# A change to a kernel

A Trainium2 kernel in Tile. Each change is traced through the code before it is run; then its result is given, and at the end why.

## The inputs

From the reference program:

~~~python
D_MODEL = 1024
BATCH = 1
SEQ = 512
DEPTH = 2
HEAD_DIM = 64
BLOCK_Q = 128
NORM_EPS = 1e-6
MLA_HEADS = 8
MLA_Q_RANK = 256
MLA_KV_RANK = 128
MLA_NOPE = 64
MLA_ROPE = 32
MLA_V = 64
ROPE_BASE = 10000.0
DIFF_HEADS = 4
DIFF_QK = 64
DIFF_V = 2 * DIFF_QK
DIL_CONFIGS = ((128, 1), (512, 4), (2048, 16))
DIL_GROUPS = len(DIL_CONFIGS)
DIL_HEADS_PER_GROUP = 4
SB_HEADS = 4
D_FF = 2816
CONV_WIDTH = 3
EVEN_SPLITS = (MLA_Q_RANK, MLA_KV_RANK, MLA_ROPE,
               DIFF_HEADS * 2 * DIFF_QK, DIFF_HEADS * 2 * DIFF_QK, DIFF_HEADS * DIFF_V)
EVEN_IN = sum(EVEN_SPLITS)
EVEN_OUT = MLA_HEADS * MLA_V + DIFF_HEADS * DIFF_V
DIL_QKV = DIL_GROUPS * DIL_HEADS_PER_GROUP * HEAD_DIM
SB_QKV = SB_HEADS * HEAD_DIM
ODD_SPLITS = (DIL_QKV, DIL_QKV, DIL_QKV, SB_QKV, SB_QKV, SB_QKV)
ODD_IN = sum(ODD_SPLITS)
ODD_OUT = DIL_HEADS_PER_GROUP * HEAD_DIM + SB_QKV
N_EVEN = (DEPTH + 1) // 2
N_ODD = DEPTH // 2
kernel_name = "hybrid_mla_diff_dilated_stickbreak_convffn"
def setup_inputs(seed: int = 0) -> dict:
    key = jax.random.key(seed)
    ks = iter(jax.random.split(key, 32))
    def nrm(shape, scale):
        return jax.random.normal(next(ks), shape, jnp.float32) * scale
    def gain(shape):
        return 1.0 + nrm(shape, 0.05)
    D = D_MODEL
    return {
        "x": nrm((BATCH, SEQ, D), 1.0),
        "ev_pre_g": gain((N_EVEN, D)),
        "ev_w_in": nrm((N_EVEN, D, EVEN_IN), D ** -0.5),
        "ev_cq_g": gain((N_EVEN, MLA_Q_RANK)),
        "ev_w_uq": nrm((N_EVEN, MLA_Q_RANK, MLA_HEADS * (MLA_NOPE + MLA_ROPE)), MLA_Q_RANK ** -0.5),
        "ev_ckv_g": gain((N_EVEN, MLA_KV_RANK)),
        "ev_w_ukv": nrm((N_EVEN, MLA_KV_RANK, MLA_HEADS * (MLA_NOPE + MLA_V)), MLA_KV_RANK ** -0.5),
        "ev_lam_q1": nrm((N_EVEN, DIFF_QK), 0.1),
        "ev_lam_k1": nrm((N_EVEN, DIFF_QK), 0.1),
        "ev_lam_q2": nrm((N_EVEN, DIFF_QK), 0.1),
        "ev_lam_k2": nrm((N_EVEN, DIFF_QK), 0.1),
        "ev_subln_g": gain((N_EVEN, DIFF_V)),
        "ev_w_out": nrm((N_EVEN, EVEN_OUT, D), EVEN_OUT ** -0.5),
        "ev_post_g": gain((N_EVEN, D)),
        "od_pre_g": gain((N_ODD, D)),
        "od_w_in": nrm((N_ODD, D, ODD_IN), D ** -0.5),
        "od_w_out": nrm((N_ODD, ODD_OUT, D), ODD_OUT ** -0.5),
        "od_post_g": gain((N_ODD, D)),
        "ffn_pre_g": gain((DEPTH, D)),
        "ffn_w_up": nrm((DEPTH, D, 2 * D_FF), D ** -0.5),
        "ffn_conv_w": nrm((DEPTH, CONV_WIDTH, 2 * D_FF), CONV_WIDTH ** -0.5),
        "ffn_conv_b": nrm((DEPTH, 2 * D_FF), 0.01),
        "ffn_w_down": nrm((DEPTH, D_FF, D), D_FF ** -0.5),
        "ffn_post_g": gain((DEPTH, D)),
    }
def setup_inputs(seed=0):
    import zlib
    import numpy as np
    out = dict(_drawn_inputs(seed))
    spreads = {}
    factors = {'ev_cq_g': 7.048,
     'ev_ckv_g': 3.572,
     'ev_lam_q2': 15.49,
     'ev_lam_k2': 56.303,
     'ffn_conv_b': 4.863,
     'ev_lam_q1': 8.0,
     'ev_lam_k1': 8.0,
     'ev_subln_g': 4.455}
    for name, (base, spread) in spreads.items():
        noise = np.random.default_rng([zlib.crc32(name.encode()), seed]).standard_normal(out[name].shape)
        drawn = base * np.exp(spread * noise) if base else spread * noise
        out[name] = __import__('jax').numpy.asarray(drawn.astype(out[name].dtype))
    for name, factor in factors.items():
        out[name] = (out[name] * factor).astype(out[name].dtype)
    return out
~~~

## The kernel

This version passes the check below. Parts that the changes do not touch are left out, as marked.

~~~python
import math
from contextlib import ExitStack
import numpy as np
import concourse.bass as bass
import concourse.tile as tile
from concourse import mybir
F32 = mybir.dt.float32
F32R = mybir.dt.float32r
BF16 = mybir.dt.bfloat16
AF = mybir.ActivationFunctionType
ALU = mybir.AluOpType
PSUM = bass.MemoryType.PSUM
SYNC = mybir.DependencyInfo(mybir.DependencyClass.Sync, mybir.DependencyReason.DATA)
P = 128
S = 512
D = 1024
NT = S // P
KD = D // P
EPS = 1e-6
BIG = 1e30
FF = 2816
NF = FF // P
HF = NF // 2
LAM_INIT = 0.8 - 0.6 * math.exp(0.0)
WARM = 16
TURN = 4
ORDER = (3, 2, 1, 0)
# ... lines 28 to 30 left out
class Weights:
    def __init__(self, nc, pool, units, depth, raw_pool=None):
        self.nc, self.pool, self.units, self.depth = nc, pool, units, depth
        self.raw_pool = raw_pool or pool
        self.raws, self.made, self.pos = [], [], 0
    def load(self):
        src, w = self.units[len(self.raws)]
        raw = self.raw_pool.tile([P, 1024], F32, tag="wraw", name="wraw", bufs=3)
        self.nc.sync.dma_start(raw[:, :w], src)
        self.raws.append(raw)
# ... lines 41 to 53 left out
    def pair(self):
        return (self.pool.tile([P, 1024], F32R, tag="wh", name="wh"),
                self.pool.tile([P, 1024], F32R, tag="wl", name="wl"))
    def split(self, h, l, raw, w):
        self.nc.scalar.copy(h[:, :w], raw[:, :w])
        self.nc.vector.tensor_tensor(l[:, :w], raw[:, :w], h[:, :w].bitcast(F32), ALU.subtract)
    def ahead(self, n):
        while len(self.made) < min(len(self.units), n):
            self._emit()
    def next(self):
        self.ahead(self.pos + self.depth)
        r = self.made[self.pos]
        self.made[self.pos] = None
        self.pos += 1
        return r
def trunk(tc, A, out):
    nc = tc.nc
    PE, ACT, DVE, POOL = nc.tensor, nc.scalar, nc.vector, nc.gpsimd
    with ExitStack() as top:
        cst = top.enter_context(tc.tile_pool(name="cst", bufs=1))
        glob = top.enter_context(tc.tile_pool(name="glob", bufs=1))
        wpool = top.enter_context(tc.tile_pool(name="wpool", bufs=5))
        chp = top.enter_context(tc.tile_pool(name="chp", bufs=2))
        gap = top.enter_context(tc.tile_pool(name="gap", bufs=1))
        GAP = 32
        def spacer(pool, w):
            POOL.memset(pool.tile([P, w], F32, tag="spacer", name="spacer", bufs=1)[:, 0:1], 0.0)
        pp = top.enter_context(tc.tile_pool(name="pp", bufs=1, space=PSUM))
        BANKS = {"a": 3, "s": 2, "t": 1, "o": 1, "n": 1}
        def bank(tag, name, *shape):
            t = pp.tile([P, S], F32, tag=tag, name=name, bufs=BANKS[tag])
            if not shape:
                return t[:]
            n = math.prod(shape)
            names = "abc"[:len(shape)]
            return t[:, :n].rearrange(f"p ({' '.join(names)}) -> p {' '.join(names)}",
                                      **dict(zip(names, shape)))
        dpool = top.enter_context(tc.tile_pool(name="dram", bufs=1, space=bass.MemoryType.DRAM))
        tc_dram = [dpool.tile([S, D], F32, tag=f"spill{n}", name=f"spill{n}") for n in range(2)]
        X = [glob.tile([P, D], F32, tag=f"X{i}", name=f"X{i}") for i in range(NT)]
        lead = cst.tile([P, 80], F32, tag="lead", name="lead")
        POOL.memset(lead[:, 0:1], 0.0)
        ident = cst.tile([P, P], F32, tag="ident", name="ident")
        epst = cst.tile([P, 4], F32, tag="epst", name="epst")
        mhalf = cst.tile([P, 4], F32, tag="mhalf", name="mhalf")
        spacer(gap, GAP)
        def load_x(i):
            nc.sync.dma_start(X[i][:], A["x"][i * P:(i + 1) * P, :])
# ... lines 102 to 105 left out
        for _ in range(WARM):
# ... lines 107 to 113 left out
        units = []
# ... lines 115 to 130 left out
        W = Weights(nc, wpool, units, 5)
# ... lines 132 to 135 left out
        def split(h, l, src):
            ACT.copy(h, src)
            DVE.tensor_tensor(l, src, h.bitcast(F32), ALU.subtract)
        def rstd(ms, more=None):
            n = ms.shape[1]
            v = chp.tile([P, 4], F32, tag="rv", name="rv", bufs=4)
            r = chp.tile([P, 4], F32, tag="rr", name="rr", bufs=4)
            POOL.tensor_tensor(v[:, :n], ms, epst[:, :n], ALU.add)
            if more is not None:
                POOL.tensor_tensor(v[:, :n], v[:, :n], more, ALU.add)
            POOL.tensor_tensor(r[:, :n], v[:, :n], mhalf[:, :n], ALU.pow)
            return r
        def mean_square(src):
            w = src.shape[1]
            junk = chp.tile([P, D], BF16, tag="junk", name="junk", bufs=1)
# ... lines 151 to 153 left out
        def new_xnT():
            return (glob.tile([P, KD, S], F32R, tag="xh", name="xh"),
                    glob.tile([P, KD, S], F32R, tag="xl", name="xl"))
# ... lines 157 to 163 left out
        def turned(i, xnT, tags, xn):
            def turn():
                for n, k0 in enumerate((0, 4)):
                    tp = bank(tags[n], "tp", 4, P)
                    for k in range(4):
                        PE.transpose(tp[:, k], xn[:, (k0 + k) * P:(k0 + k + 1) * P], ident[:])
                    d = (slice(None), slice(k0, k0 + 4), slice(i * P, (i + 1) * P))
                    split(xnT[0][d], xnT[1][d], tp)
            return turn
        def part_of(t, ms, n, a, g, between=None, dve_first=False):
# ... lines 174 to 182 left out
            junk = chp.tile([P, D], BF16, tag="junk", name="junk", bufs=1)
# ... lines 184 to 191 left out
        def begin_sum():
            return chp.tile([P, 2], F32, tag="ms", name="ms2", bufs=4)
        def residual(i, parts, g, dst=None, at=None):
            t, ms = at or begin()
            last = 0 if parts[1] is None else 1
# ... lines 197 to 208 left out
        def mm3(o, lh, ll, rh, rl, first, last, more=False):
            PE.matmul(o, lh, rh, start=first, stop=False, skip_group_check=more)
            PE.matmul(o, lh, rl, start=False, stop=False, skip_group_check=more)
            PE.matmul(o, ll, rh, start=False, stop=last, skip_group_check=more)
        def skewed(units, fillers=(), every=1):
            depth = max(len(u) for u in units)
            state = [None] * len(units)
            fillers = list(fillers)
            for step in range(len(units) + depth - 1):
                if fillers and step % every == every - 1:
                    fillers.pop(0)()
                for d in range(depth):
                    n = step - d
                    if 0 <= n < len(units) and d < len(units[n]):
                        state[n] = units[n][d](state[n])
            for f in fillers:
                f()
        def row_product(acc, terms, first, last, halves=(0, 1)):
            for half in halves:
                c = slice(half * S, half * S + S)
                for n, (lh, ll, wh, wl) in enumerate(terms):
                    mm3(acc[half], lh, ll, wh[:, c], wl[:, c], first and n == 0, last and n == len(terms) - 1)
# ... lines 231 to 257 left out
                            t = glob.tile([P, KD, S], F32, tag="xh", name="t2")
# ... lines 259 to 277 left out
        def ffn(layer, xnT, pending, final):
            with ExitStack() as es:
                fp = es.enter_context(tc.tile_pool(name=f"fp{layer}", bufs=1, reuse_waits="tile"))
                sp = es.enter_context(tc.tile_pool(name=f"fs{layer}", bufs=3, reuse_waits="tile"))
# ... lines 282 to 395 left out
                PLAN = {"a": (lambda s: 3 - 2 * s, 0, 0), "b": (lambda s: 5 - s, 0, 1), "c": (lambda s: 2 - 2 * s, 1, 0)}
                def later_product(m, s, n, ws, part=slice(0, S)):
                    at, w, half = PLAN[m]
# ... lines 399 to 423 left out
                nx = None if final else new_xnT()
# ... lines 425 to 464 left out
                for s in range(2):
                    for m in "abc":
# ... lines 467 to 472 left out
                        if len(turns) > 1 and s == 1 and m != "c":
                            turns.pop(0)()
                return nx, turns
        def even():
            with ExitStack() as es:
                ap = es.enter_context(tc.tile_pool(name="ea", bufs=1, reuse_waits="tile"))
                dqk = [ap.tile([P, 2, S], F32, tag=f"dqk{h}", name=f"dqk{h}") for h in range(4)]
                dq, dk = [t[:, 0] for t in dqk], [t[:, 1] for t in dqk]
                dv = ap.tile([P, NT, 512], F32, tag="dv", name="dv")
                oM = (ap.tile([P, 4, S], F32R, tag="omh", name="omh"),
                      ap.tile([P, 4, S], F32R, tag="oml", name="oml"))
                g_pre = gain("ev_pre_g", 0)
                nc.sync.dma_start(ident[:], A["ident"])
                for n, i in enumerate(ORDER[1:]):
                    W.load()
# ... lines 488 to 513 stand in the diff
                    mk = [mp.tile([P, S], F32, tag=f"mk{h}", name=f"mk{h}") for h in range(8)]
                    mv = mp.tile([P, NT, 512], F32, tag="mv", name="mv")
# ... lines 516 to 538 stand in the diff
                        nc.sync.dma_start(rtab[:], A["rope_tok"])
                        nc.sync.dma_start(qtab[:], A["rope_q"])
                        for i in ORDER:
                            t = slice(i * P, (i + 1) * P)
                            a = bank("a", "ac")
                            for k in range(KD):
                                wh, wl = wc[k // 2]
                                c = slice((k % 2) * 416, (k % 2 + 1) * 416)
                                mm3(a[:, :416], xh[:, k, t], xl[:, k, t], wh[:, c], wl[:, c], k == 0, k == KD - 1)
                            rq = mean_square(a[:, 0:256])
                            rk = mean_square(a[:, 256:384])
                            ctok = cp.tile([P, 4, P], F32, tag="ctok", name="ctok", bufs=2)
                            cf = ctok[:].rearrange("p a b -> p (a b)")
                            ra = cp.tile([P, 2, 32], F32, tag="ra", name="ra", bufs=2)
                            DVE.tensor_tensor(ra[:, 0], a[:, 384:416], rtab[:, i, 0], ALU.mult)
                            DVE.tensor_tensor(ra[:, 1, 0:16], a[:, 400:416], rtab[:, i, 1, 0:16], ALU.mult)
                            DVE.tensor_tensor(ra[:, 1, 16:32], a[:, 384:400], rtab[:, i, 1, 16:32], ALU.mult)
                            DVE.tensor_tensor(ctok[:, 3].rearrange("p (a b) -> p a b", a=4),
                                              ra[:, 0:1].to_broadcast([P, 4, 32]),
                                              ra[:, 1:2].to_broadcast([P, 4, 32]), ALU.add)
                            DVE.scalar_tensor_tensor(cf[:, 0:256], a[:, 0:256], rq[:, 0:1], cgain[:, 0:256],
                                                     ALU.mult, ALU.mult)
                            DVE.scalar_tensor_tensor(cf[:, 256:384], a[:, 256:384], rk[:, 0:1], cgain[:, 256:],
                                                     ALU.mult, ALU.mult)
                            tp = bank("tn"[i % 2], "tc", 4, P)
                            for k in range(4):
                                PE.transpose(tp[:, k], ctok[:, k], ident[:])
                            split(cT[0][:, :, t], cT[1][:, :, t], tp[:, 0:3])
# ... lines 567 to 573 stand in the diff
                        for p2 in range(4):
                            for z in range(2):
                                h = 2 * p2 + z
                                acc = bank("a", "auq")
                                for k in range(2):
                                    mm3(acc[:], uq[k][0][:, h * P:(h + 1) * P], uq[k][1][:, h * P:(h + 1) * P],
                                        ch[:, k], cl[:, k], k == 0, k == 1)
                                DVE.tensor_tensor(mq[h][:], acc[:], qtab[:, z], ALU.mult)
                            he, ho = mk[2 * p2], mk[2 * p2 + 1]
                            if p2:
                                DVE.tensor_copy(he[64:128, :], mk[0][64:128, :])
                                DVE.tensor_copy(ho[0:64, :], mk[1][0:64, :])
                            acc = bank("a", "auk")
                            mm3(acc[:], kvh[:, p2 * P:(p2 + 1) * P], kvl[:, p2 * P:(p2 + 1) * P],
                                ch[:, 2], cl[:, 2], True, True)
                            ACT.copy(he[0:64, :], acc[0:64, :])
                            ACT.copy(ho[64:128, :], acc[64:128, :])
                            i = p2
                            t = slice(i * P, (i + 1) * P)
                            acc = bank("a", "auv")
# ... lines 594 to 685 stand in the diff
                W2.depth = 1
                make = W2.pair
                def pair():
                    if len(W2.made) < 2:
# ... lines 690 to 786 stand in the diff
                                    turns.pop(0)()
                                if n:
                                    j, tj = norms.pop()
                                    rj = mean_square(X[j][:])
                        part_of(t, ms, 1, accs[i][1], g_post)
                        r = rstd(ms[:, 0:1], ms[:, 1:2])
                        if n:
# ... lines 794 to 801 stand in the diff
                return nx, [turn_next, turns[1]]
        def odd(xnT, pending):
            xh, xl = xnT
            with ExitStack() as es:
                ap = es.enter_context(tc.tile_pool(name="oa", bufs=1, reuse_waits="tile"))
                cq = [ap.tile([P, S], F32, tag=f"cq{u}", name=f"cq{u}") for u in range(6)]
                ck = [ap.tile([P, S], F32, tag=f"ck{u}", name=f"ck{u}") for u in range(6)]
                cv = ap.tile([P, NT, 256], F32, tag="cv", name="cv")
                cv12 = ap.tile([P, 4, 512], F32, tag="cv12", name="cv12")
                tab12 = ap.tile([P, 2, 4, P], F32, tag="tab12", name="tab12")
                nc.scalar.dma_start(tab12[:], A["dil_tab12"])
# ... lines 813 to 815 left out
                on = ap.tile([P, NT, 4, 66], F32, tag="on", name="on")
                sb = es.enter_context(tc.tile_pool(name="sb", bufs=1, reuse_waits="tile"))
                sq, sk = [[t[:, u] for u in range(2)] for t in (sb.tile([P, 2, S], F32, tag="sq", name="sq"),
                                                                sb.tile([P, 2, S], F32, tag="sk", name="sk"))]
                sv = sb.tile([P, NT, 256], F32, tag="sv", name="sv")
# ... lines 821 to 826 left out
                def proj_T(dst, scale, permuted, on_act):
                    acc = bank("a", "apt")
                    wh, wl = W.next()
# ... lines 830 to 840 left out
                def proj_V(dst):
                    ws = [W.next() for _ in range(2)]
                    def tile_V(i):
                        t = slice(i * P, (i + 1) * P)
                        a = bank("a", "apv")
                        for k in range(KD):
                            wh, wl = ws[k // 4]
# ... lines 848 to 855 left out
                for i in ORDER:
                    t = slice(i * P, (i + 1) * P)
                    a = bank("a", "av12")
                    for k in range(KD):
                        if k == KD // 2 and pending:
                            pending.pop(0)()
                        wh, wl = ws[k // 2]
                        c = slice((k % 2) * 512, (k % 2 + 1) * 512)
                        mm3(a[:], xh[:, k, t], xl[:, k, t], wh[:, c], wl[:, c], k == 0, k == KD - 1)
                    st = sb.tile([P, 512], F32, tag="sp", name="vst", bufs=2)
# ... lines 866 to 874 left out
                off = (0, 512, 896, 1152, 1280)
                spans = ((0, 0, 512), (1, 512, 896), (2, 896, 1280))
                def sb_scores(u):
# ... lines 878 to 889 left out
                    sps = []
# ... lines 891 to 964 left out
                    def f(s):
                        pt = sb.tile([P, 2, 2, 2, P], F32, tag="sp", name="pt12", bufs=2)
                        for y in range(2):
                            tp = bank("tn"[y], "t12", 2, 2, P)
                            for rr in range(2):
                                for g in range(2):
                                    PE.transpose(tp[:, rr, g], s[:, y, rr, g], ident[:])
                            if y:
                                ACT.copy(pt[:, y], tp)
                            else:
                                DVE.tensor_copy(pt[:, y], tp)
                        return pt
                    return f
                def value12(hp, rp):
                    def f(pt):
                        if rp == 0:
                            o12[hp] = bank("o", "o12", 2, 4, 64)
                        for y in range(2):
                            for rr in range(2):
                                r = 2 * rp + rr
                                for g in range(2):
                                    c = g * 256 + (2 * hp + y) * 64
                                    PE.matmul(o12[hp][:, y, r], pt[:, y, rr, g], cv12[:, r, c:c + 64],
                                              start=(g == 0), stop=(g == 1))
                        if rp:
                            for y in range(2):
                                DVE.tensor_copy(ob[:, :, 2 * hp + y, 0:64], o12[hp][:, y])
# ... lines 992 to 1067 left out
                    def f(m):
                        tp = bank("t", "tpo", 2, P)
                        for k in range(2):
                            PE.transpose(tp[:, k], m[:, k * P:(k + 1) * P], ident[:])
                        q = slice(i * P, (i + 1) * P)
                        for k in range(2):
                            split(oG[0][k][:, q], oG[1][k][:, q], tp[:, k])
# ... lines 1075 to 1157 left out
        tiles = np.stack([cols(u[:, :FF], P), cols(u[:, FF:], P)], 1)
# ... lines 1159 to 1165 left out
    half = 16
# ... lines 1167 to 1169 left out
    c2, s2 = np.concatenate([cos, cos], 1), np.concatenate([-sin, sin], 1)
    r["rope_tok"] = np.stack([c2, s2], 1).reshape(NT, P, 2, 32).transpose(1, 0, 2, 3).astype(f)
    sc = -(96 ** -0.5)
    one = np.ones((64, S))
    te = np.concatenate([one, c2.T, s2.T], 0) * sc
    to = np.concatenate([c2.T, s2.T, one], 0) * sc
# ... lines 1176 to 1198 left out
    A = {n: nc.dram_tensor(f"in_{n}", v.shape, mybir.dt.from_np(v.dtype), kind="ExternalInput").ap()
         for n, v in arrays.items()}
# ... lines 1201 to 1205 left out
~~~

## The check

Each version is built for the chip and then run in the instruction-level simulator with its race detector on. The run must end, and the outputs must be finite and agree with the reference within bounds. A version can fail by a data race, a semaphore race, a deadlock, NaN or inf, wrong values, a read of memory that it has not written, or a refusal by the build. The simulator fills memory that was never written with NaN and refuses most reads of bytes that still belong to an earlier tile. Tile gives a tile its slot at its first write; tiles of one tag take their slots in the order in which the code first writes them, while other ready work may be reordered; a deadlock over slots is found when the kernel is built.

## Change 1, to the kernel above

~~~diff
--- before.py
+++ after.py
@@ -488,26 +488,93 @@
                     load_x(i)
                 xnT = new_xnT()
                 xh, xl = xnT
-                def softmax_negated(sc, ps, table, n, bufs, reads=None):
-                    s = sc.tile([P, S], F32, tag="s", name="s", bufs=bufs)
-                    st = sc.tile([P, 2], F32, tag="st", name="st", bufs=6)
-                    m = DVE.tensor_tensor_reduce(out=s[:, :n], in0=ps, in1=table, scale=1.0, scalar=3e38,
-                                                 op0=ALU.add, op1=ALU.min, accum_out=st[:, 0:1])
-                    if reads is not None:
-                        reads.append(m.ins.name)
+                sx = es.enter_context(tc.tile_pool(name="sx", bufs=1, reuse_waits="tile"))
+                def softmax_negated(ps, table, n):
+                    s = sx.tile([P, S], F32, tag="s", name="s", bufs=4)
+                    st = sx.tile([P, 4], F32, tag="st", name="st", bufs=6)
+                    DVE.tensor_tensor_reduce(out=s[:, :n], in0=ps, in1=table, scale=1.0, scalar=3e38,
+                                             op0=ALU.add, op1=ALU.min, accum_out=st[:, 0:1])
                     ACT.activation(s[:, :n], s[:, :n], AF.Exp, bias=st[:, 0:1], scale=-1.0,
                                    accum_out=st[:, 1:2])
                     return s, st
-                def transposed(sc, s, nb, on_act, tag, bufs=3):
-                    tp = bank(tag, "tpp", 4, P)
-                    for j in range(nb):
-                        PE.transpose(tp[:, j], s[:, j * P:(j + 1) * P], ident[:])
-                    pt = sc.tile([P, 4, P], F32, tag="pt", name="pt", bufs=bufs)
-                    if on_act:
-                        ACT.copy(pt[:, :nb], tp[:, :nb])
+                def diff_qk(h, z):
+                    acc = bank("a", "aqk")
+                    wh, wl = W.next()
+                    for k in range(KD):
+                        mm3(acc, wh[:, k * P:(k + 1) * P], wl[:, k * P:(k + 1) * P],
+                            xh[:, k], xl[:, k], k == 0, k == KD - 1)
+                        yield
+                    if z == 0:
+                        ACT.activation(dq[h], acc, AF.Copy, scale=-0.125)
                     else:
-                        DVE.tensor_copy(pt[:, :nb], tp[:, :nb])
-                    return pt
+                        DVE.tensor_copy(dk[h], acc)
+                def diff_v(tiles):
+                    accs = [bank("a", "av") for _ in tiles]
+                    for k in range(KD):
+                        wh, wl = wv[k // 2]
+                        c = slice((k % 2) * 512, (k % 2 + 1) * 512)
+                        for a, i in zip(accs, tiles):
+                            t = slice(i * P, (i + 1) * P)
+                            mm3(a, xh[:, k, t], xl[:, k, t], wh[:, c], wl[:, c], k == 0, k == KD - 1)
+                            yield
+                    DVE.tensor_copy(dv[:, tiles[0]], accs[0])
+                    ACT.copy(dv[:, tiles[1]], accs[1])
+                class Fill:
+                    def __init__(self, *parts):
+                        self.parts = list(parts)
+                    def __call__(self, n):
+                        while n and self.parts:
+                            try:
+                                next(self.parts[0])
+                                n -= 1
+                            except StopIteration:
+                                self.parts.pop(0)
+                    def end(self):
+                        self(1000)
+                everything = {PE.engine, DVE.engine, ACT.engine, POOL.engine}
+                alibi, subg, neglam = [], [], []
+                def tables():
+                    for n in range(2):
+                        alibi.append(chp.tile([P, 2, S], F32, tag="s", name="alibi"))
+                        nc.scalar.dma_start(alibi[n][:], A["alibi"][:, 2 * n:2 * n + 2])
+                    nc.scalar.dma_start(dv[:, 0], A["mla_mask"])
+                    t = chp.tile([P, S], F32, tag="junk", name="small", bufs=1)
+                    g, lamb, lj = t[:, :P], t[:, P:P + 256].rearrange("p (a b) -> p a b", a=4), t[:, 384:448]
+                    nc.scalar.dma_start(g, A["ev_subln_g"][0:1, :].partition_broadcast(P))
+                    nc.scalar.dma_start(lamb, A["ev_lam"].partition_broadcast(P))
+                    v = chp.tile([P, 8], F32, tag="lam", name="lam", bufs=1)
+                    for z in range(2):
+                        DVE.tensor_tensor_reduce(out=lj, in0=lamb[:, 2 * z], in1=lamb[:, 2 * z + 1], scale=1.0,
+                                                 scalar=0.0, op0=ALU.mult, op1=ALU.add, accum_out=v[:, z:z + 1])
+                    ACT.activation(v[:, 2:4], v[:, 0:2], AF.Exp)
+                    DVE.tensor_tensor(v[:, 4:5], v[:, 3:4], v[:, 2:3], ALU.subtract)
+                    DVE.tensor_scalar(v[:, 5:6], v[:, 4:5], -LAM_INIT, None, ALU.add)
+                    DVE.tensor_scalar(g, g, 1.0 - LAM_INIT, None, ALU.mult)
+                    subg.append(g)
+                    neglam.append(v[:, 5:6])
+                otoks, dens, d_s, d_pt, d_r = {}, {}, {}, {}, {}
+                D_UNITS = [(h, i) for h in range(4) for i in ORDER]
+                def d_score(m):
+                    h, i = D_UNITS[m]
+                    w = (i + 1) * P
+                    if i == ORDER[0]:
+                        dens[h] = sx.tile([P, 6, NT], F32, tag="den", name="den", bufs=2)
+                    s_ps = [bank("s", "sps") for _ in range(2)]
+                    for z in range(2):
+                        r = slice(z * 64, (z + 1) * 64)
+                        PE.matmul(s_ps[z][:, :w], dq[h][r, i * P:(i + 1) * P], dk[h][r, :w], start=True, stop=True)
+                    d_s[m] = [softmax_negated(s_ps[z][:, :w], alibi[h // 2][:, h % 2, 384 - i * P:], w)
+                              for z in (1, 0)]
+                def d_combine(m):
+                    h, i = D_UNITS[m]
+                    w = (i + 1) * P
+                    (s2, st2), (s1, st1) = d_s[m]
+                    v = dens[h][:, :, i:i + 1]
+                    DVE.reciprocal(v[:, 0], st2[:, 1:2])
+                    DVE.scalar_tensor_tensor(v[:, 1], v[:, 0], st1[:, 1:2], neglam[0], ALU.mult, ALU.mult)
+                    DVE.scalar_tensor_tensor(s1[:, :w], s2[:, :w], v[:, 1], s1[:, :w], ALU.mult, ALU.add)
+                    DVE.reciprocal(v[:, 2], st1[:, 1:2])
+                    d_s[m] = s1
                 with ExitStack() as e1:
                     mp = e1.enter_context(tc.tile_pool(name="em", bufs=1, reuse_waits="tile"))
                     mq = [mp.tile([P, S], F32, tag=f"mq{h}", name=f"mq{h}") for h in range(8)]
@@ -516,23 +583,12 @@
                     for n, i in enumerate(ORDER):
                         normalise(i, g_pre, xnT, "tn" if i % 2 else "ss")()
                         W.ahead((2, 3, 4, 4)[n])
-                    def diff_qk(h, z):
-                        acc = bank("a", "aqk")
-                        wh, wl = W.next()
-                        for k in range(KD):
-                            mm3(acc, wh[:, k * P:(k + 1) * P], wl[:, k * P:(k + 1) * P],
-                                xh[:, k], xl[:, k], k == 0, k == KD - 1)
-                        if z == 0:
-                            ACT.activation(dq[h], acc, AF.Copy, scale=-0.125)
-                        else:
-                            DVE.tensor_copy(dk[h], acc)
                     with ExitStack() as e2:
                         cp = e2.enter_context(tc.tile_pool(name="ec", bufs=1, reuse_waits="tile"))
                         cgain = cp.tile([P, 384], F32, tag="cgain", name="cgain")
                         rtab = cp.tile([P, NT, 2, 32], F32, tag="rtab", name="rtab")
                         qtab = cp.tile([P, 2, S], F32, tag="qtab", name="qtab")
-                        cT = (cp.tile([P, 3, S], F32R, tag="cth", name="cth"),
-                              cp.tile([P, 3, S], F32R, tag="ctl", name="ctl"))
+                        cT = [o[:, :3] for o in oM]
                         wc = [W.next() for _ in range(4)]
                         nc.sync.dma_start(cgain[:, :256], A["ev_cq_g"][0:1, :].partition_broadcast(P))
                         nc.sync.dma_start(cgain[:, 256:], A["ev_ckv_g"][0:1, :].partition_broadcast(P))
@@ -567,7 +623,8 @@
                             ACT.copy(mk[0][64:128, t], tp[64:128, 3])
                             ACT.copy(mk[1][0:64, t], tp[0:64, 3])
                         for z in range(2):
-                            diff_qk(0, z)
+                            Fill(diff_qk(0, z)).end()
+                        tables()
                         ch, cl = cT
                         uq = [W.next() for _ in range(2)]
                         kvh, kvl = W.next()
@@ -594,92 +651,81 @@
                             mm3(acc[:], ch[:, 2, t], cl[:, 2, t], kvh[:, 512:], kvl[:, 512:], True, True)
                             ACT.copy(mv[:, i], acc[:])
                     sc = e1.enter_context(tc.tile_pool(name="esc", bufs=1, reuse_waits="tile"))
-                    mmask = sc.tile([P, S], F32, tag="mmask", name="mmask")
-                    nc.scalar.dma_start(mmask[:], A["mla_mask"])
-                    def score(p2, i, z):
-                        def f(_):
-                            h, w = 2 * p2 + z, (i + 1) * P
-                            s_ps = bank("s", "sps")
-                            PE.matmul(s_ps[:, :w], mq[h][:, i * P:(i + 1) * P], mk[h][:, :w], start=True, stop=True)
-                            s, st = softmax_negated(sc, s_ps[:, :w], mmask[:, 384 - i * P:], w, 3)
-                            rd = sc.tile([P, 1], F32, tag="rd", name="rd", bufs=4)
-                            DVE.reciprocal(rd[:], st[:, 1:2])
-                            DVE.tensor_scalar(s[:, :w], s[:, :w], rd[:, 0:1], None, ALU.mult)
-                            return s
-                        return f
-                    pts = {}
+                    M_UNITS = [(p2, i, z) for p2 in range(4) for i in range(NT) for z in range(2)]
+                    M = len(M_UNITS)
                     off = (0, 512, 896, 1152, 1280)
-                    def turn(p2, i, z):
-                        def f(s):
-                            if i == 0:
-                                pts[p2, z] = sc.tile([P, 1280], F32, tag="pt", name="pt", bufs=3)
-                            pt = pts[p2, z]
-                            tp = bank("tn"[z], "tpp", 4, P)
-                            for j in range(i + 1):
-                                PE.transpose(tp[:, j], s[:, j * P:(j + 1) * P], ident[:])
-                            for j in range(0, i + 1, 2):
-                                n = min(2, i + 1 - j)
-                                c = off[j] + (i - j) * P
-                                d = off[j + 1] - off[j] - P
-                                o = pt[:, c:c + P] if n == 1 else pt[:, c:c + 2 * d].rearrange(
-                                    "p (a b) -> p a b", a=2)[:, :, 0:P]
-                                t = tp[:, j] if n == 1 else tp[:, j:j + 2]
-                                if z:
-                                    ACT.copy(o, t)
-                                else:
-                                    DVE.tensor_copy(o, t)
-                        return f
-                    def value(p2, i, z):
-                        def f(_):
-                            if i < NT - 1 or z == 0:
-                                return
-                            o = bank("o", "o")
-                            for j in range(NT):
-                                for y in range(2):
-                                    h = 2 * p2 + y
-                                    PE.matmul(o[y * 64:(y + 1) * 64, j * P:], mv[:, j, h * 64:(h + 1) * 64],
-                                              pts[p2, y][:, off[j]:off[j + 1]], start=(j == 0), stop=(j == NT - 1))
-                            split(oM[0][:, p2], oM[1][:, p2], o)
-                        return f
-                    wv = []
-                    def diff_v(i):
-                        if not wv:
-                            wv.extend(W.next() for _ in range(4))
-                        t = slice(i * P, (i + 1) * P)
-                        a = bank("a", "av")
-                        for k in range(KD):
-                            wh, wl = wv[k // 2]
-                            c = slice((k % 2) * 512, (k % 2 + 1) * 512)
-                            mm3(a, xh[:, k, t], xl[:, k, t], wh[:, c], wl[:, c], k == 0, k == KD - 1)
-                        if i % 2 == 0:
-                            DVE.tensor_copy(dv[:, i], a)
-                        else:
-                            ACT.copy(dv[:, i], a)
-                    skewed([[g(p2, i, z) for g in (score, turn, value)]
-                            for p2 in range(4) for i in range(NT) for z in range(2)],
-                           [lambda i=i: diff_v(i) for i in range(NT)], 100)
+                    m_s, pts = {}, {}
+                    def m_score(n):
+                        p2, i, z = M_UNITS[n]
+                        h, w = 2 * p2 + z, (i + 1) * P
+                        s_ps = bank("s", "sps")
+                        PE.matmul(s_ps[:, :w], mq[h][:, i * P:(i + 1) * P], mk[h][:, :w], start=True, stop=True)
+                        m_s[n] = softmax_negated(s_ps[:, :w], dv[:, 0, 384 - i * P:], w)
+                    def m_scale(n):
+                        w = (M_UNITS[n][1] + 1) * P
+                        s, st = m_s[n]
+                        DVE.reciprocal(st[:, 2:3], st[:, 1:2])
+                        DVE.tensor_scalar(s[:, :w], s[:, :w], st[:, 2:3], None, ALU.mult)
+                    def m_turn(n):
+                        p2, i, z = M_UNITS[n]
+                        s, _ = m_s.pop(n)
+                        if i == 0:
+                            pts[p2, z] = sc.tile([P, 1280], F32, tag="pt", name="pt", bufs=3)
+                        pt = pts[p2, z]
+                        tp = bank("tn"[z], "tpp", 4, P)
+                        for j in range(i + 1):
+                            PE.transpose(tp[:, j], s[:, j * P:(j + 1) * P], ident[:])
+                        for j in range(0, i + 1, 2):
+                            n = min(2, i + 1 - j)
+                            c = off[j] + (i - j) * P
+                            d = off[j + 1] - off[j] - P
+                            o = pt[:, c:c + P] if n == 1 else pt[:, c:c + 2 * d].rearrange(
+                                "p (a b) -> p a b", a=2)[:, :, 0:P]
+                            t = tp[:, j] if n == 1 else tp[:, j:j + 2]
+                            if z:
+                                ACT.copy(o, t)
+                            else:
+                                DVE.tensor_copy(o, t)
+                    def m_values(p2):
+                        o = bank("o", "o")
+                        for j in range(NT):
+                            for y in range(2):
+                                h = 2 * p2 + y
+                                PE.matmul(o[y * 64:(y + 1) * 64, j * P:], mv[:, j, h * 64:(h + 1) * 64],
+                                          pts[p2, y][:, off[j]:off[j + 1]], start=(j == 0), stop=(j == NT - 1))
+                        return o
+                    W.depth = 1
+                    wv = [W.next() for _ in range(4)]
+                    assert len(W.made) == 13
+                    made = {2: 14, 21: 15, 25: 16, 29: 17}
+                    fill = Fill(diff_v((3, 2)), diff_v((1, 0)), *[diff_qk(h, z) for h in range(1, 4) for z in range(2)])
+                    o = None
+                    with tc.manual_schedule(engines=everything):
+                        for n in range(M + 2):
+                            if n + 2 in made:
+                                W.load()
+                            m = n - M
+                            if 0 <= n - 1 < M:
+                                m_scale(n - 1)
+                            if m == 1:
+                                d_combine(0)
+                            if 0 <= n - 2 < M:
+                                m_turn(n - 2)
+                            if n < M:
+                                m_score(n)
+                            else:
+                                d_score(m)
+                            if n % 8 == 2 and n > 8:
+                                o = m_values(n // 8 - 1)
+                            fill(1 if n < M else 3)
+                            if n % 8 == 3 and n > 8:
+                                split(oM[0][:, n // 8 - 1], oM[1][:, n // 8 - 1], o)
+                            if n in made:
+                                W.ahead(made[n])
+                        o = m_values(3)
                 sc = es.enter_context(tc.tile_pool(name="esd", bufs=1, reuse_waits="tile"))
                 oD = (sc.tile([P, 4, S], F32R, tag="odh", name="odh"),
                       sc.tile([P, 4, S], F32R, tag="odl", name="odl"))
-                subg = sc.tile([P, P], F32, tag="subg", name="subg")
-                nc.scalar.dma_start(subg[:], A["ev_subln_g"][0:1, :].partition_broadcast(P))
-                lamb = sc.tile([P, 4, 64], F32, tag="lamb", name="lamb")
-                nc.scalar.dma_start(lamb[:], A["ev_lam"].partition_broadcast(P))
-                reads = []
-                neglam = sc.tile([P, 1], F32, tag="neglam", name="neglam")
-                alibi = sc.tile([P, 4, S], F32, tag="alibi", name="alibi")
-                nc.scalar.dma_start(alibi[:], A["alibi"])
-                lj = sc.tile([P, 64], F32, tag="lj", name="lj")
-                ls = sc.tile([P, 2], F32, tag="ls", name="ls")
-                for z in range(2):
-                    DVE.tensor_tensor_reduce(out=lj[:], in0=lamb[:, 2 * z], in1=lamb[:, 2 * z + 1], scale=1.0,
-                                             scalar=0.0, op0=ALU.mult, op1=ALU.add, accum_out=ls[:, z:z + 1])
-                le = sc.tile([P, 2], F32, tag="le", name="le")
-                ACT.activation(le[:], ls[:], AF.Exp)
-                ld = sc.tile([P, 1], F32, tag="ld", name="ld")
-                DVE.tensor_tensor(ld[:], le[:, 1:2], le[:, 0:1], ALU.subtract)
-                DVE.tensor_scalar(neglam[:], ld[:], -LAM_INIT, None, ALU.add)
-                DVE.tensor_scalar(subg[:], subg[:], 1.0 - LAM_INIT, None, ALU.mult)
                 g_post, g_next = gain("ev_post_g", 0), gain("ffn_pre_g", 0)
                 wx = es.enter_context(tc.tile_pool(name="ewx", bufs=2, reuse_waits="tile"))
                 W2 = Weights(nc, wx, [(A["ev_w_out"][k], 1024) for k in range(3)], 3, wpool)
@@ -690,97 +736,96 @@
                         return make()
                     return [ap.tile([P, D], F32R, tag=f"dqk{n}", name="wo") for n in range(2)]
                 W2.pair = pair
-                wout = [W2.next() for _ in range(2)]
-                nx = new_xnT()
-                otoks, dens = {}, {}
-                def score(h, i):
-                    def f(_):
-                        w = (i + 1) * P
-                        if i == ORDER[0]:
-                            otoks[h] = sc.tile([P, NT, P], F32, tag="otok", name="otok2", bufs=2)
-                            dens[h] = sc.tile([P, 6, NT], F32, tag="den", name="den", bufs=2)
-                        s_ps = [bank("s", "sps") for _ in range(2)]
-                        with tc.high_priority():
-                            for z in range(2):
-                                r = slice(z * 64, (z + 1) * 64)
-                                m = PE.matmul(s_ps[z][:, :w], dq[h][r, i * P:(i + 1) * P], dk[h][r, :w],
-                                              start=True, stop=True)
-                                if z:
-                                    tc.keep_in_program_order(m)
-                                else:
-                                    for n in reads:
-                                        tc.add_manual_dep(m.ins, n, SYNC, reason="both banks")
-                        reads.clear()
-                        (s2, st2), (s1, st1) = [softmax_negated(sc, s_ps[z][:, :w], alibi[:, h, 384 - i * P:], w, 5, reads)
-                                                for z in (1, 0)]
-                        v = dens[h][:, :, i:i + 1]
-                        DVE.reciprocal(v[:, 0], st2[:, 1:2])
-                        DVE.scalar_tensor_tensor(v[:, 1], v[:, 0], st1[:, 1:2], neglam[:], ALU.mult, ALU.mult)
-                        DVE.scalar_tensor_tensor(s1[:, :w], s2[:, :w], v[:, 1], s1[:, :w], ALU.mult, ALU.add)
-                        DVE.reciprocal(v[:, 2], st1[:, 1:2])
-                        return s1
-                    return f
-                def turn(h, i):
-                    return lambda s: transposed(sc, s, i + 1, i % 2, "t")
-                def value(h, i):
-                    def f(pt):
-                        o = bank("o", "o", P)
-                        for j in range(i + 1):
-                            PE.matmul(o[:], pt[:, j], dv[:, j, h * P:(h + 1) * P], start=(j == 0), stop=(j == i))
-                        v, otok = dens[h][:, :, i:i + 1], otoks[h]
-                        DVE.tensor_scalar(otok[:, i], o[:], v[:, 2], None, ALU.mult)
-                        jk = sc.tile([P, P], BF16, tag="jk", name="jk")
-                        ACT.activation(jk[:], otok[:, i], AF.Square, scale=P ** -0.5, accum_out=v[:, 3])
-                        return rstd(v[:, 3])
-                    return f
-                def norm(h, i):
-                    def f(r):
-                        o = otoks[h][:, i]
-                        DVE.scalar_tensor_tensor(o, o, r[:, 0:1], subg[:], ALU.mult, ALU.mult)
-                    return f
-                def finish(h):
-                    def f(_):
-                        tp = bank("t", "tpo", NT, P)
-                        for i in range(NT):
-                            PE.transpose(tp[:, i], otoks[h][:, i], ident[:])
-                        split(oD[0][:, h], oD[1][:, h], tp.rearrange("p a b -> p (a b)"))
-                    return f
+                def d_turn(m):
+                    h, i = D_UNITS[m]
+                    s = d_s.pop(m)
+                    tp = bank("t", "tpp", 4, P)
+                    for j in range(i + 1):
+                        PE.transpose(tp[:, j], s[:, j * P:(j + 1) * P], ident[:])
+                    pt = sc.tile([P, 4, P], F32, tag="pt", name="pt", bufs=3)
+                    (ACT.copy if i % 2 else DVE.tensor_copy)(pt[:, :i + 1], tp[:, :i + 1])
+                    d_pt[m] = pt
+                def d_value(m):
+                    h, i = D_UNITS[m]
+                    if i == ORDER[0]:
+                        otoks[h] = sc.tile([P, NT, P], F32, tag="otok", name="otok2", bufs=2)
+                    pt = d_pt.pop(m)
+                    o = bank("o", "o", P)
+                    for j in range(i + 1):
+                        PE.matmul(o[:], pt[:, j], dv[:, j, h * P:(h + 1) * P], start=(j == 0), stop=(j == i))
+                    v, otok = dens[h][:, :, i:i + 1], otoks[h]
+                    DVE.tensor_scalar(otok[:, i], o[:], v[:, 2], None, ALU.mult)
+                    jk = sc.tile([P, P], BF16, tag="jk", name="jk")
+                    ACT.activation(jk[:], otok[:, i], AF.Square, scale=P ** -0.5, accum_out=v[:, 3])
+                    d_r[m] = rstd(v[:, 3])
+                def d_norm(m):
+                    h, i = D_UNITS[m]
+                    o = otoks[h][:, i]
+                    DVE.scalar_tensor_tensor(o, o, d_r.pop(m)[:, 0:1], subg[0], ALU.mult, ALU.mult)
+                def d_finish(h):
+                    tp = bank("n" if h < 3 else "t", "tpo", NT, P)
+                    for i in range(NT):
+                        PE.transpose(tp[:, i], otoks[h][:, i], ident[:])
+                    split(oD[0][:, h], oD[1][:, h], tp.rearrange("p a b -> p (a b)"))
                 def normed(i, r, t):
                     for c in (slice(0, S), slice(S, D)):
                         DVE.scalar_tensor_tensor(t[:, c], X[i][:, c], r[:, 0:1], g_next[:, c], ALU.mult, ALU.mult)
                 BANK = {3: "aa", 2: "an", 1: "ss", 0: "aa"}
-                accs = {}
+                accs, wout = {}, {}
                 def project(i, half, part):
                     q = slice(i * P, (i + 1) * P)
+                    c = slice(half * S, half * S + S)
                     if i not in accs:
                         accs[i] = [bank(tag, "ao") for tag in BANK[i]]
                     o = (oM, oD)[part]
-                    while len(wout) < 4 * part + 4:
-                        wout.append(W.next())
-                    terms = [(o[0][:, k, q], o[1][:, k, q], *wout[4 * part + k]) for k in range(4)]
-                    row_product(accs[i], terms, part == 0, part == 1, (half,))
-                units = []
-                for h in range(4):
-                    for i in ORDER:
-                        st = [score(h, i), turn(h, i), value(h, i), norm(h, i)]
-                        if i == ORDER[-1]:
-                            st.append(finish(h))
-                        units.append(st)
-                fillers = [lambda h=h, z=z: diff_qk(h, z) for h in range(1, 4) for z in range(2)]
-                last = fillers.pop()
-                fillers.append(lambda: (last(), wout.append(W2.next())))
-                early = [(i, half) for i in (3, 2) for half in range(2)]
-                fillers += [lambda i=i, half=half: project(i, half, 0) for i, half in early]
-                skewed(units, fillers, 2)
-                wout.extend(W.next() for _ in range(4))
+                    for k in range(4):
+                        if 4 * part + k not in wout:
+                            wout[4 * part + k] = W.next()
+                        wh, wl = wout[4 * part + k]
+                        mm3(accs[i][half], o[0][:, k, q], o[1][:, k, q], wh[:, c], wl[:, c],
+                            part == 0 and k == 0, part == 1 and k == 3)
+                        yield
+                N = len(D_UNITS)
+                early = [(i, half) for i in (3, 2, 1) for half in range(2)]
+                fill.parts += [project(*e, 0) for e in early]
+                made = {3: (W, 18), 5: (W, 19), 6: (W2, 1), 7: (W, 20), 8: (W2, 2), 9: (W, 21), 10: (W2, 3),
+                        11: (W, 22), 13: (W, 23), 15: (W, 24)}
+                quota = [0, 0] + [5] * 2 + [4] * 8 + [3] * 4 + [4] * 3
                 norms, turns = [], []
-                with tc.manual_schedule(engines={PE.engine, DVE.engine, ACT.engine, POOL.engine}):
+                with tc.manual_schedule(engines=everything):
+                    W.ahead(17)
+                    split(oM[0][:, 3], oM[1][:, 3], o)
+                    for m in range(2, N + 3):
+                        if m + 1 in made:
+                            made[m + 1][0].load()
+                        if 0 <= m - 3 < N:
+                            d_norm(m - 3)
+                        if m - 1 < N:
+                            d_combine(m - 1)
+                        if m - 2 < N:
+                            d_turn(m - 2)
+                        if m < N:
+                            d_score(m)
+                        n = quota[m]
+                        fill(n - n // 2)
+                        if m - 2 < N:
+                            d_value(m - 2)
+                        if (m - 3) % 4 == 3 and m > 3 and m < N + 2:
+                            d_finish((m - 3) // 4)
+                        fill(n // 2)
+                        if m in made:
+                            w, k = made[m]
+                            w.ahead(k)
+                            if w is W2:
+                                wout[k - 1] = w.next()
+                    fill.end()
+                    d_finish(3)
                     for n, i in enumerate(ORDER):
                         t, ms = begin() if n < 2 else (ap.tile([P, D], F32, tag=f"dqk{n}", name="t"), begin_sum())
                         for half in range(2):
                             for part in range(2):
                                 if part or (i, half) not in early:
-                                    project(i, half, part)
+                                    Fill(project(i, half, part)).end()
                             if half == 0:
                                 part_of(t, ms, 0, accs[i][0], g_post, dve_first=True)
                                 if n > 1:
@@ -794,8 +839,11 @@
                             normed(j, rj, tj)
                         DVE.scalar_tensor_tensor(X[i][:], t[:], r[:, 0:1], X[i][:], ALU.mult, ALU.add)
                         norms.append((i, t))
+                        if n == 0:
+                            nx = new_xnT()
                         turns.append(turned(i, nx, "to" if n < 2 else "na", t))
                     r = mean_square(X[i][:])
+                W.depth = 5
                 def turn_next():
                     turns[0]()
                     normed(i, r, t)
~~~

### Trace

**1. Hunks in order.**
- Hunk A adds pool `sx` (`s` 4 bufs, `st` 6, `den` 2). `diff_qk` and `diff_v` become generators driven by `Fill`. `tables()` uses `chp` tags `s`, `junk` and `lam` and puts the MLA mask in `dv[:, 0]`. `d_score` and `d_combine` are new.
- Hunk B removes the old eager `diff_qk` and makes `cT` a view of `oM`.
- Hunk C runs `Fill(diff_qk(0, z)).end()`, then `tables()`.
- Hunk D rewrites the MLA loop under `manual_schedule`, with banks `s`, `t`, `n`, `o`, `a`, tag `pt` (3) and weight units 13 to 16.
- Hunk E drops the local `subg`, `lamb` and `alibi` tiles.
- Hunk F rewrites the differential loop with `quota`, `made` and a `project` generator.
- Hunk G changes the closing loop: `Fill(project(...)).end()`, later `new_xnT()`, and `W.depth = 5`.

**2. `cT = [o[:, :3] for o in oM]`.** The last readers of `ch` and `cl` are the up-projections before `esc`. The first new write of `oM` is `split(oM[0][:, n // 8 - 1], ...)` at n = 11, later in program order and in the same tile, so the dependency is tracked. The dtype F32R and width 3 of 4 both fit.

**3. `tables()`.** Does `small` fit tag `junk`? It is 512 × 4 = 2048 bytes, and the BF16 `[P, 1024]` tile is also 2048. The columns are g 0..127, lamb 128..383 and lj 384..447, all disjoint. `v[:, 0:2]` is written by the accumulators, 2:4 by Exp, then 4 and 5 follow in order. `mean_square` also takes `junk`, but its calls come before `tables()` or after the last `d_norm`, so the one slot is free by program order. `begin()` and `gain` are left out, so their tags cannot be read. The `alibi` tiles are last read in `d_score(15)`.

**4. The mask in `dv[:, 0]`: is it overwritten too soon?** `diff_v((3, 2))` yields 2 × 8 = 16 times. `fill(1)` runs at n = 0..15 and takes exactly those 16. At n = 16 the first `next` resumes past the last yield, performs the copies to dv 3 and 2, raises StopIteration and is popped without lowering the count; then `diff_v((1, 0))` gives its first yield. Its 16 yields take n = 16..31. Its `ACT.copy(dv[:, tiles[1]], ...)`, which writes `dv[:, 0]`, runs on the resume at n = 32. The last mask reader is `m_score(31)` at n = 31. The mask survives. A rule for later steps: the copy after a generator's last yield is emitted only on the following `next`.

**5. Slots in the MLA loop.**
- `pt`: (0,0), (0,1) and (1,0) occupy three. The tile for (1,1) is first written by `m_turn(9)` at n = 11, after `m_values(0)` at n = 10 read (0,0).
- `s`: n = 32 has `m_turn(30)` and then two tiles for `d_score(0)`, reusing the slots of 28 and 29. At n = 33 the slots of 30 and 31 are used, both already transposed. At m = 2, `d_combine(0)` and `d_turn(0)` precede `d_score(2)`.
- Bank `o`: values at 10, 18, 26 are split at 11, 19, 27. The final one is split before `d_value(0)`.
- Bank `a`: two accumulators are open at a time, and the copies precede reuse far enough for three banks.

No cycle appears here.

**6. Weights.** Nine units are consumed through `kvh`, and with depth 5 the ninth `next` calls `ahead(13)`. Depth 1 then adds none during `wv`, so the assertion of 13 holds. Unit 13 takes the slot of unit 8 (`kv`), already read. Unit 14 at n = 21 takes wv0, whose last matmuls are at n = 19. Unit 15 at 25 takes wv1 (done at 23), and unit 16 at 29 takes wv2 (done at 27). `_emit` is left out.

**7. Are `dq[h]` and `dk[h]` written before `d_score` needs them?** The fill order after `diff_v` is (1,0), (1,1), (2,0), (2,1), (3,0), (3,1), each with KD = 8 yields.
- n = 32: `fill(3)` finishes `diff_v`, then takes k = 0, 1, 2 of (1,0). Total 3.
- n = 33: k = 3, 4, 5. Total 6.
- m = 2: `quota[2]` = 5. `fill(3)` takes k = 6, 7, resumes (copy to `dq[1]`, pop), then takes k = 0 of (1,1). `fill(2)` takes k = 1, 2. Total 11.
- m = 3: `quota[3]` = 5. `fill(3)` takes k = 3, 4, 5; `fill(2)` takes k = 6, 7. Total 16, and n reaches 0, so `while n and self.parts` stops with the generator suspended at its last `yield`.

The line `DVE.tensor_copy(dk[h], acc)` for h = 1 has therefore not been emitted.

**8. The trip m = 4.** `D_UNITS[4]` is (1, 3). The body order is `d_norm(1)`, `d_combine(3)`, `d_turn(2)`, `d_score(4)`, and only then `fill(n - n // 2)`. `d_score(4)` emits `PE.matmul(s_ps[z][:, :w], dq[h][r, ...], dk[h][r, :w], ...)` with w = 512. `dk[1]` is `dqk[1][:, 1]`. Who else writes it earlier? The only prior write to that tile is the `dq` half. The `wo` and `t` tiles of the same tags come later. The old code's eager `diff_qk` emitted the copy inside the call; the generator form does not.

**9. Can ordering rescue it?** Dependencies follow program order, so a copy traced after the matmul becomes a write-after-read partner and waits for the matmul. `manual_schedule` lists PE and DVE, so no reordering is invited either. The matmul reads a half-tile never written.

**10. Middle and last heads.** The total is 32 at the end of m = 7, and `d_score(8)` needs `dk[2]`; it is 48 at the end of m = 11, and `d_score(12)` needs `dk[3]`. The same one-resume lag occurs at both. Head 0 is safe because `.end()` drains it.

**11. The rest.** The quota from m = 12 adds 24, equal to six early projections of four yields, and `fill.end()` clears the remainder. Projection accumulators use a,a / a,n / s,s; the `s` banks for i = 1 begin at total 64, which is reached at m = 17, after `d_score(15)`. `d_finish` uses bank `n` for h < 3. Projection (2,0) starts after total 56 and claims `n` on its first `next`, at m = 14; `d_finish(2)` falls where (m − 3) % 4 == 3, at m = 14, before the second fill. Total 54 is passed at m = 13 and 57 at m = 14's second fill, after `d_finish(2)`. The bank order holds.

**12. Weighing.** One fault is certain on every schedule: at m = 4 the score matmul reads `dk[1]` before its only write is issued. The forecast is a read of never-written memory.

Verdict before the run: it reads memory that it has not written, or goes out of bounds (chance of passing: 6 in 100).

### Result

The version read memory that it had not written, or went out of bounds.

~~~text
RuntimeError: Attempt to read data for sbuf tensor dqk1_114 (id: 17) accessed memory that's uninitialized
~~~

## Trying a fix

Steps 7 and 8 found it: the tensor `dqk1_114` in the message is the tile behind `dq[1]` and `dk[1]`, read by `d_score(4)` before its `dk[1]` half is written. Each `diff_qk` copy must belong to its eighth counted step; that cures step 10's heads too.

~~~diff
--- before.py
+++ after.py
@@ -504,9 +504,11 @@
                         mm3(acc, wh[:, k * P:(k + 1) * P], wl[:, k * P:(k + 1) * P],
                             xh[:, k], xl[:, k], k == 0, k == KD - 1)
-                        yield
+                        if k < KD - 1:
+                            yield
                     if z == 0:
                         ACT.activation(dq[h], acc, AF.Copy, scale=-0.125)
                     else:
                         DVE.tensor_copy(dk[h], acc)
+                    yield
                 def diff_v(tiles):
                     accs = [bank("a", "av") for _ in tiles]
~~~

Each `diff_qk` still yields eight times, so totals 16, 32 and 48 still fall at the ends of trips 3, 7 and 11, now with the `dk` copy issued. Bank and weight order stay as before, and `diff_v` keeps its late copy over the mask. Bank `a` is only released earlier. What remains is a second fault that the early stop hid in the later trips or in left-out lines such as `_emit`. Chance of passing: 85 in 100.

The patched version passed the check.

The pass confirms that the read of unwritten `dqk1` is gone; the patched version was not run on a chip. It cures the fault, for heads 2 and 3 too, and keeps the eight-step split. "Each `diff_qk` copy must" is too strong: the `dq[1]` copy already came at m = 2, before its reader. `diff_v` keeps its late copy, which `d_value(0)` at m = 2 still follows.

## Why change 1 failed

The rule, taken from the code's program order: a read traced before the only write of its bytes cannot depend on that write. Before the change `diff_qk` was an ordinary call that issued its copy before returning, so no step budget could part the two. A chip would be harmed (not run): `d_score(4)` would use leftover SBUF bytes, since the copy came only in the first fill of m = 4.

The trace in hindsight. The forecast was right. Step 7 decided it, with step 8 placing the read; its counts 3, 6, 11 and 16 hold on recount.

Step 5 misplaces `d_combine(0)`: it runs under `if m == 1`, at n = 33, and m = 2 runs `d_combine(1)`.

Step 11 is false in "begin at total 64, which is reached at m = 17": the totals are 64 at m = 16 and 68 at m = 17. The two `s` banks of i = 1 are first written at steps 65 and 69. It is also false in that (2, 0) "claims `n` on its first `next`": a slot is given at the first write, and `n` is first written by (2, 1), at step 61 in m = 16. The order after `d_finish(2)` holds all the same.

Step 9 inferred the effect of `manual_schedule`; the first result settles that nothing rescued the read. Steps 3 and 6 left `begin()`, `gain` and `_emit` open; the pass shows no fault from them in the patched version.

To carry over. When work is turned into a generator fed by a step budget, count which `next` issues the code after the last yield, and check that it comes before the first reader of that result.
